# A change to a kernel

A Trainium2 kernel in raw Bass. Each change is traced through the code before it is run; then its result is given, and at the end why.

## The inputs

From the reference program:

~~~python
D_MODEL = 1024
BATCH = 1
SEQ = 256
DEPTH = 2
N_HEADS = 16
N_KV_GROUPS = 2
HEADS_PER_GROUP = N_HEADS // N_KV_GROUPS
HEAD_DIM = 64
N_KV_PARTS = 6
N_BRANCH = 3
L_CMP = 32
STRIDE_CMP = 16
L_SLC = 64
N_SEL = 16
WINDOW = 512
Q_CHUNK = 64
CONV_WIDTH = 31
FFN_HIDDEN = -(-(8 * D_MODEL) // (3 * 256)) * 256
EPS = 1e-6
NEG = -1e30
FORCE = 1e9
DEPTH_2 = 1
N_MEM = 256
D_MIX = D_MODEL
ML_HEADS = 4
ML_DH = D_MIX // 2 // ML_HEADS
ML_W = ML_HEADS * ML_DH
ML_CHUNK = 64
CONV_W = 4
FX_HEADS = 8
FX_DH = (D_MIX - ML_W) // FX_HEADS
FX_W = FX_HEADS * FX_DH
Q_BLOCK = 128
X_HEADS = 4
X_DH = D_MODEL // X_HEADS
D_FF = 4 * D_MODEL
IN_SIZES = (2 * ML_W, ML_W, ML_W, ML_HEADS, ML_HEADS, FX_W, FX_W, FX_W, FX_HEADS)
IN_COLS = 4 * ML_W + 2 * ML_HEADS + 3 * FX_W + FX_HEADS
_drawn_inputs = setup_inputs
def setup_inputs(seed=0):
    out = dict(first_inputs(seed))
    for name, value in second_inputs(seed + 1).items():
        if name != "x":
            out[name + "_2"] = value
    return out
def setup_inputs(seed=0):
    import zlib
    import numpy as np
    out = dict(_drawn_inputs(seed))
    spreads = {}
    factors = {'a_ln_b': 3.12,
     'cmp_pos_k': 8.0,
     'b_norm': 4.921,
     'ml_conv_b_2': 8.0,
     'ml_b_i_2': 64.0,
     'ml_b_f_2': 34.936,
     'fx_b_f_2': 26.168,
     'ln_x_2': 5.077,
     'ln_mem_2': 3.583}
    for name, (base, spread) in spreads.items():
        noise = np.random.default_rng([zlib.crc32(name.encode()), seed]).standard_normal(out[name].shape)
        drawn = base * np.exp(spread * noise) if base else spread * noise
        out[name] = __import__('jax').numpy.asarray(drawn.astype(out[name].dtype))
    for name, factor in factors.items():
        out[name] = (out[name] * factor).astype(out[name].dtype)
    return out
~~~

## The kernel

This version passes the check below. Parts that the changes do not touch are left out, as marked.

~~~python
from contextlib import ExitStack
import concourse.bass as bass
from concourse import mybir
F32 = mybir.dt.float32
F32R = mybir.dt.float32r
ACT = mybir.ActivationFunctionType
ALU = mybir.AluOpType
AX = mybir.AxisListType
P = 128
S, D = 256, 1024
TT = S // P
KT = D // P
# ... lines 13 to 18 left out
HEADS, GROUPS, DH = 16, 2, 64
NCMP = 15
MLH, MLD = 4, 128
FXH = 8
XH = 4
D_FF = 4 * D
# ... lines 25 to 31 stand in the diff
        ("ml_conv_b_2", 8), ("ln_x_2", 8), ("ln_mem_2", 8), ("ln2_2", 8)]
CONV, FFN0, NSA, FFN1, MID, IN2, MEM, CROSS, FF, LAST = range(10)
def build_kernel(nc, a, out):
# ... lines 35 to 40 left out
    with ctx:
# ... lines 42 to 45 left out
        def sem(name):
            return ctx.enter_context(nc.semaphore(name))
# ... lines 48 to 51 left out
        xn = halves("xn", [P, KT, S])
        ffa = halves("ffa", [P, 4, S])
        act = sb("act", [P, 7184])
        actf = act[:, :]
# ... lines 56 to 58 left out
        vf = v[:, :, :].rearrange("p a b -> p (a b)")
        qT = sb("qT", [P, KT, S])
        qTf = qT[:, :, :].rearrange("p a b -> p (a b)")
# ... lines 62 to 99 left out
        bank = [ctx.enter_context(nc.psum_tensor(f"bank{i}", [P, 512], F32)) for i in range(8)]
        def weights_of(i):
            return pt[:, i % 4, :] if i % 4 < 2 else scaled[:, i % 4 - 2, :]
# ... lines 103 to 108 stand in the diff
        pos = ptf[0:32, 256:512]
        pw2_row = qT[0:1, 0:4, :].rearrange("p a b -> p (a b)")
        QUAD, NQ = 32, P // 32
        ROUNDS, SPAN = 8, S + 28
        CONV_DVE = [0, 1]
        CONV_PE = [2, 3, 4, 5, 6, 7]
        RING = 3
        u_rows = nc.dram_tensor("u_rows", (KT, P, PAD + S), F32, kind="Internal").ap()
        quad_u = actf[:, 0:RING * NQ * SPAN].rearrange("p (r a x) -> p r a x", a=NQ, x=SPAN)
        at = RING * NQ * SPAN
        quad_w = actf[:, at:at + RING * NQ * ROUNDS * QUAD].rearrange("p (r a j c) -> p r a j c", a=NQ, j=ROUNDS, c=QUAD)
        quad_taps = ptf[:, 512:512 + NQ * KT * ROUNDS].rearrange("p (a f j) -> p a f j", a=NQ, f=KT)
        quad_one = ptf[:, 768:768 + QUAD]
        window = ptf[:, 0:2 * 32 * 2 * NCMP].rearrange("p (b l g n) -> p b l g n", b=2, l=32, g=GROUPS)
        BIAS = 416
        biases = actf[:, 0:HEADS * BIAS].rearrange("p (h c) -> p h c", c=BIAS)
        k2 = vf[:, 0:1024].rearrange("p (g b k) -> p g b k", g=GROUPS, b=2)
        vtok = vf[:, 1024:1536].rearrange("p (t b c) -> p t b c", t=TT, b=2)
        memk = actf[:, 0:2048].rearrange("p (f m) -> p f m", m=S)
        memv = actf[:, 2048:4096].rearrange("p (t c) -> p t c", t=TT)
        MLV = MLD + 1
        mlv = actf[:, 4096:4096 + TT * MLH * MLV].rearrange("p (t h c) -> p t h c", t=TT, c=MLV)
        mlo = actf[:, 5136:6160].rearrange("p (t c) -> p t c", t=TT)
        fxv = actf[:, 6160:7184].rearrange("p (t c) -> p t c", t=TT)
        row = scaled[0:FXH, :, :].rearrange("p a b -> p (a b)").rearrange("p (r t) -> p r t", t=S)
        memraw = actf[:, 0:2048].rearrange("p (t n) -> p t n", t=TT)
        uf = u[:, :, :].rearrange("p a b -> p (a b)")
# ... lines 136 to 142 stand in the diff
        cmp_hid = u[0:DH, 5:7, PAD:PAD + S].rearrange("p g (e j o n) -> p g e j o n", e=2, j=4, o=2)
        cmp_hid_g = u[0:DH, 5:7, PAD:PAD + S].rearrange("p g (e c) -> p g e c", e=2)
# ... lines 145 to 207 left out
        window_ready = sem("window_ready")
        cmp_zero = sem("cmp_zero")
        cmp_score = sem("cmp_score")
        cmp_shifted = sem("cmp_shifted")
        cmp_exp = sem("cmp_exp")
        cmp_weighed = sem("cmp_weighed")
        kv_dve = sem("kv_dve")
        kv_act = sem("kv_act")
# ... lines 216 to 221 stand in the diff
        exp_done = sem("exp_done")
        dve_link = sem("dve_link")
# ... lines 224 to 231 left out
        o_ready = sem("o_ready")
# ... lines 233 to 254 left out
        chunks, chunk_of, freed, is_split, used_cols = [], {}, [], [], []
        def chunk(stage, parts, by=None, to_split=True, cols=SLOT):
# ... lines 257 to 265 left out
        def wide(stage, w, start, width, by=None):
# ... lines 267 to 301 left out
        wide("gates", a["b_w_in"][0], D, 48, (q_done, 1))
        for c in range(4):
            wide("q", a["b_w_in"][0], 256 * c, 256, (q_done, c + 2))
        residual("b_out", a["b_w_out"][0], 8)
# ... lines 306 to 323 left out
        for c in range(4):
            wide("xq", a["w_xq_2"][0], 256 * c, 256, (q_done, 5 + c + 1))
# ... lines 326 to 337 left out
        def splitter(emit):
            at = [0]
            def through(c):
                while at[0] <= min(c, len(chunks) - 1):
                    if is_split[at[0]]:
                        emit(at[0], nth[at[0]])
                    at[0] += 1
            return through
        stage_before = {FFN0: "pw2", NSA: "ffn0_out", FFN1: "b_out", MID: "ffn1_out", CROSS: "out2",
# ... lines 347 to 349 left out
        turning = [CONV, FFN0, NSA, FFN1, IN2, MEM, CROSS, FF]
        gains = {CONV: [("a_norm", 0)], FFN0: [("ffn_norm", 0)], NSA: [("kv_norm", 0), ("b_norm", 0)],
                 FFN1: [("ffn_norm", 8)], IN2: [("ln1_2", 0)], MEM: [("ln_mem_2", 0)],
# ... lines 353 to 357 left out
        h_order = [FFN0, NSA, FFN1, MID, IN2, CROSS, FF, LAST]
        residuals = [FFN0, NSA, FFN1, MID, CROSS, FF, LAST]
# ... lines 360 to 371 left out
        diag_order = [CONV, FFN0, NSA, FFN1, IN2, MEM]
        r_order = [FFN0, NSA, FFN1, IN2]
        added = {FFN0: FFN0, NSA: NSA, FFN1: FFN1, IN2: MID, CROSS: CROSS, FF: FF}
# ... lines 375 to 430 left out
        def _(pool):
# ... lines 432 to 484 left out
            for k in (NSA, FFN1, MID, IN2):
# ... lines 486 to 498 left out
        def _(sc):
# ... lines 500 to 509 left out
            def square(k, src, t, ready):
                sc.wait_ge(*ready)
# ... lines 512 to 529 left out
            def take_hi(k, which=0, ns=range(4)):
                name, off = gains[k][which]
                for n in ns:
                    if which == 0:
                        sc.wait_ge(turned, 4 * turning.index(k) + n + 1)
                    for kt in (2 * n, 2 * n + 1):
                        g = col[name] + off + kt
                        x = nc.scalar.activation(xn[0][:, kt, :], bank[n][:, S * (kt % 2):S * (kt % 2) + S], ACT.Copy,
# ... lines 538 to 558 left out
            for ft in range(KT):
# ... lines 560 to 563 left out
                nc.scalar.activation(softf[:, S * (ft % 4):S * (ft % 4) + S], bank[ft % 4][:, S:2 * S], ACT.Sigmoid,
                                     bias=vecT[:, col["a_pw1_b"] + 8 + ft:col["a_pw1_b"] + 9 + ft]
# ... lines 566 to 577 left out
            for n, ft in enumerate(CONV_PE):
                sc.wait_ge(quad_done, n + 1)
                nc.scalar.activation(v[:, ft, :], bank[4 + n % 4][:, 0:S], ACT.Identity,
                                     bias=vecT[:, col["a_dw_b"] + ft:col["a_dw_b"] + ft + 1]
                                     ).then_inc(conv_out, 1)
            for j in range(2):
                sc.wait_ge(centred, j + 1)
                nc.scalar.activation(actf[:, D * j:D * j + D], vf[:, D * j:D * j + D],
                                     ACT.Square).then_inc(squared, 1)
            sc.wait_ge(stat_done, 2)
            nc.scalar.activation(softf[:, 0:S], bank[1][:, 0:S], ACT.Sqrt, bias=eps_col[:, :]).then_inc(std_ready, 1)
            for ft in range(KT):
                sc.wait_ge(normed, ft // 2 + 1)
                nc.scalar.activation(v[:, ft, :], v[:, ft, :], ACT.Silu,
                                     bias=vecT[:, col["a_ln_b"] + ft:col["a_ln_b"] + ft + 1],
                                     scale=vecT[:, col["a_ln_g"] + ft:col["a_ln_g"] + ft + 1]
                                     ).then_inc(silu_ready, 1)
            def ffn_act(which):
                stage = f"ffn{which}"
                def hidden_hi(ft):
# ... lines 598 to 601 left out
                    nc.scalar.activation(ffa[0][:, ft % 4, :], ptf[:, b], ACT.Copy).then_inc(ffa_hi, 1)
# ... lines 603 to 615 left out
            def nsa_exp(i):
                s = scores_of(i)
                sc.wait_ge(shifted, i + 1)
                for n, piece in enumerate(NSA_PIECES):
                    x = nc.scalar.activation(s[:, piece], s[:, piece], ACT.Exp, scale=-1.0,
                                             bias=nmax[:, i % 2, n:n + 1], accum_out=rsum[:, i % 2, n:n + 1])
                x.then_inc(exp_done, 1)
            def cmp_exps(g):
                sc.wait_ge(cmp_shifted, g + 1)
                part = cmp_s[:, :, P * g:P * g + P]
                nc.scalar.activation(part, part, ACT.Exp, scale=DH ** -0.5).then_inc(cmp_exp, 1)
# ... lines 627 to 633 left out
            for g in range(GROUPS):
                for e in range(2):
                    at = (2 + g) * NCMP
                    x = nc.scalar.activation(cmp_hid[:, g, e, :, e, 0:NCMP], bank[7][0:DH, at:at + NCMP].unsqueeze(1)
                                             .broadcast_to([DH, 4, NCMP]), ACT.Silu)
            x.then_inc(kv_act, 1)
            sc.wait_ge(q_done, 1)
            for t in range(TT):
# ... lines 642 to 652 stand in the diff
                        d = slice(DH * e, DH * e + DH)
                        nc.scalar.activation(cmp_k[d, :, e, 0:NCMP], bank[7][d, 64:64 + GROUPS * NCMP]
                                             .rearrange("p (g n) -> p g n", g=GROUPS), ACT.Copy)
                    nc.scalar.activation(cmp_v[:, :, :], bank[7][:, S:2 * S].rearrange("p (g c) -> p g c", g=GROUPS),
                                         ACT.Copy).then_inc(kv_act, 1)
            def nsa_evac(i):
# ... lines 659 to 662 left out
                if i in CMP_TURN:
                    nc.scalar.activation(cmp_t[:, CMP_TURN.index(i), P:S], bank[5][:, 384:512], ACT.Copy)
                nc.scalar.activation(dst[:, 384:768], bank[5][:, 0:384], ACT.Copy).then_inc(pt_act, 1)
# ... lines 666 to 672 stand in the diff
                    if i + 2 < HEADS:
# ... lines 674 to 681 stand in the diff
            mem_src = a["mem_2"][0].rearrange("(t p) n -> p t n", p=P)
            sc.dma_start(memraw, mem_src).then_inc(mem_loaded, 16)
            sc.dma_start(gain_row[:, :], a["final_norm"].rearrange("(a n) -> a n", a=1)
                         .broadcast_to([P, D])).then_inc(gains_loaded, 16)
            boundary(FFN1)
            diagonals_of(FFN1)
# ... lines 688 to 728 left out
            def mlstm_exp(i):
                sc.wait_ge(ml_shift, i + 1)
                w = soft[:, i % 2, :]
                nc.scalar.activation(w[:, 0:S], w[:, 0:S], ACT.Exp, bias=rcol[:, 0, i:i + 1])
                nc.scalar.activation(w[:, S:3 * P], w[:, S:3 * P], ACT.Exp,
                                     bias=rcol[:, 1, i:i + 1]).then_inc(ml_exp, 1)
# ... lines 735 to 743 left out
            def fx_exp(i):
                n, s = HEADS + i, soft[:, i % 3, :]
                sc.wait_ge(shifted, n + 1)
                nc.scalar.activation(s[:, 0:P], s[:, 0:P], ACT.Exp, scale=-1.0, bias=nmax[:, i % 2, 0:1],
                                     accum_out=rsum[:, i % 2, 0:1])
                nc.scalar.activation(s[:, P:3 * P], s[:, P:3 * P], ACT.Exp, scale=-1.0,
                                     bias=nmax[:, i % 2, 1:2],
# ... lines 751 to 762 left out
            for i in range(FXH):
# ... lines 764 to 766 left out
                if i % 2 == 0 and i:
                    out_hi(HEADS + i, ffa[0][:, i // 2 - 1, :], bank[1 + 2 * ((i // 2 - 1) % 2)][:, 0:S])
# ... lines 769 to 771 left out
            out_hi(HEADS + FXH, ffa[0][:, 3, :], bank[3][:, 0:S])
            for t in range(TT):
                sc.wait_ge(ml_turned, t + 1)
                nc.scalar.activation(xn[0][:, 0:MLH, tok(t)], bank[4 + t][:, :].rearrange("p (h c) -> p h c", h=MLH),
                                     ACT.Copy).then_inc(o_hi, 1)
            boundary(CROSS)
            def x_exp(i):
                n = HEADS + FXH + i
                sc.wait_ge(shifted, n + 1)
                for t in range(TT):
                    x = nc.scalar.activation(soft[:, i % 2, S * t:S * t + S], bank[4 + i % 2][:, S * t:S * t + S],
                                             ACT.Exp, scale=rx[:, t:t + 1], bias=nmax[:, i % 2, 2 + t:3 + t],
                                             accum_out=rsum[:, i % 2, t:t + 1])
                x.then_inc(exp_done, 1)
            for b in range(4):
# ... lines 787 to 790 left out
                sc.wait_ge(q_done, 6 + b)
# ... lines 792 to 796 left out
                x.then_inc(q_ready, 1)
# ... lines 798 to 803 left out
            def x_out_hi(i):
                out_hi(HEADS + FXH + i + 1, xn[0][:, 2 * i:2 * i + 2, :].rearrange("p f t -> p (f t)"), bank[i][:, :])
# ... lines 806 to 813 left out
            for g in range(D_FF // S):
# ... lines 815 to 826 left out
                nc.scalar.activation(ffa[0][:, 2 * (g % 2):2 * (g % 2) + 2, :].rearrange("p f t -> p (f t)"),
# ... lines 828 to 832 left out
        def _(ve):
# ... lines 834 to 838 left out
            def less_hi(dst, src, hi):
                return nc.vector.tensor_tensor(dst, src, hi.bitcast(F32), ALU.subtract)
            def split(c, m):
                ve.wait_ge(split_hi, m + 1)
                n, (hi, lo) = used_cols[c], split_slot[m % SPLITS]
                less_hi(lo[:, 0:n], raw[c % RAWS][:, 0:n], hi[:, 0:n]).then_inc(split_lo, 1)
            through = splitter(split)
            def take(k, which=0, ns=range(4)):
                name, off = gains[k][which]
                for n in ns:
                    ve.wait_ge(xn_hi, xn_before[k] + 4 * which + n + 1)
                    for kt in (2 * n, 2 * n + 1):
                        g = col[name] + off + kt
                        x = nc.vector.scalar_tensor_tensor(
                            out=xn[1][:, kt, :], in0=bank[n][:, S * (kt % 2):S * (kt % 2) + S],
                            scalar=vecT[:, g:g + 1], in1=xn[0][:, kt, :].bitcast(F32),
# ... lines 855 to 886 left out
            def copy_rows(k):
                ve.wait_ge(r_turned, r_order.index(k) + 1)
                link(nc.vector.tensor_copy(rows_r, bank[7][:, 0:S]))
            def by_rows_r(dst, src, f):
                return nc.vector.tensor_tensor(dst, src, rows_r.unsqueeze(1).broadcast_to([P, f, S]), ALU.mult)
# ... lines 892 to 969 left out
            for j in range(2):
                ve.wait_ge(squared, j + 1)
                x = nc.vector.tensor_tensor(actf[:, D * j:D * j + 512], actf[:, D * j:D * j + 512],
                                            actf[:, D * j + 512:D * j + D], ALU.add)
# ... lines 974 to 977 left out
            link(nc.vector.tensor_tensor(actf[:, 0:512], actf[:, 0:512], actf[:, D:D + 512], ALU.add))
            nc.vector.tensor_tensor(actf[:, 0:S], actf[:, 0:S], actf[:, S:2 * S], ALU.add).then_inc(squares_summed, 1)
# ... lines 980 to 985 left out
            def silu_halves(g):
                ve.wait_ge(silu_ready, 2 * g + 2)
                part = (slice(None), slice(2 * g, 2 * g + 2))
                nc.vector.tensor_copy(xn[0][part], v[part]).then_inc(silu_hi, 1)
                ve.wait_ge(silu_hi, g + 1)
                less_hi(xn[1][part], v[part], xn[0][part]).then_inc(silu_lo, 1)
# ... lines 992 to 997 left out
            def glu(which):
                stage = f"ffn{which}"
                def hidden(ft):
# ... lines 1001 to 1005 left out
                    less_hi(ffa[1][:, ft % 4, :], ptf[:, b], ffa[0][:, ft % 4, :]).then_inc(ffa_ready, 1)
                for ft in range(FT):
                    through(chunk_of[stage + "_in"][ft] + 2)
                    if ft == 0:
                        copy_rows((FFN0, FFN1)[which])
                    ve.wait_ge(up_done, UP0[stage] + ft + 1)
                    nc.vector.tensor_tensor(softf[:, S * (ft % 4):S * (ft % 4) + S], bank[ft % 4][:, 0:S], rows_r,
# ... lines 1013 to 1022 left out
            for b in range(2):
                x = nc.vector.tensor_tensor(kvs[:, b, :], bank[(4, 7)[b]][:, S * b:S * b + S], rows_r, ALU.mult)
            link(x)
            for b in range(2):
                kv = kvs[:, b, :].rearrange("p (n l) -> p l n", l=16)
                for part in range(2):
                    ls = slice(16 * part, 16 * part + 16)
                    for g in range(GROUPS):
                        half = slice(DH * g, DH * g + DH)
# ... lines 1032 to 1037 stand in the diff
            for half in range(2):
                for g in range(GROUPS):
                    part = slice(DH * g, DH * g + DH)
                    nc.vector.tensor_tensor(k2[DH * half:DH * half + DH, g, :, :],
                                            bank[5][part, :].rearrange("p (b k) -> p b k", b=2),
                                            rows_r[part, :].unsqueeze(1).broadcast_to([DH, 2, S]),
                                            ALU.mult).then_inc(kv_dve, 1)
            through(chunk_of["q"][1])
            for t in range(TT):
                nc.vector.tensor_scalar(vtok[:, t, :, :].rearrange("p b c -> p (b c)"), bank[6][:, S * t:S * t + S],
                                        rstd[:, TT * NSA + t:TT * NSA + t + 1], None, ALU.mult).then_inc(kv_dve, 1)
            def q_scaled(b):
                ve.wait_ge(q_done, b + 2)
                by_rows_r(qT[:, 2 * b:2 * b + 2, :], bank[Q_BANK[b]][:, :].rearrange("p (f t) -> p f t", f=2),
                          2).then_inc(q_ready, 1)
            through(chunk_of["q"][2])
            ve.wait_ge(gates_done, 1)
            ve.wait_ge(consts_built, 9)
            link(nc.vector.tensor_scalar(gates[:, 0, 0:HEADS], gates[:, 0, 0:HEADS], valid[:, 0:1], None, ALU.mult))
            gate_of = gates[:, :, :].rearrange("p t (b h) -> p t b h", b=3)
# ... lines 1058 to 1065 stand in the diff
                if i >= 4:
                    ve.wait_ge(p_turned, i - 3)
                for n, piece in enumerate(NSA_PIECES):
                    t, branch = n // 2, n % 2
                    if t == 0:
                        src, bias = bank[i % 2][:, piece], biases[:, i, 0:P]
                    else:
                        src, bias = bank[2 + i % 2][:, S * branch:S * branch + S], biases[:, i, P:3 * P]
                    x = nc.vector.tensor_tensor_reduce(out=scores_of(i)[:, piece], in0=src, in1=bias,
                                                       scale=-DH ** -0.5, scalar=3e38, op0=ALU.add, op1=ALU.min,
                                                       accum_out=nmax[:, i % 2, n:n + 1])
                x.then_inc(shifted, 1)
# ... lines 1078 to 1091 left out
            def nsa_evac(i):
# ... lines 1093 to 1095 left out
                dst = weights_of(i)
                if i in CMP_TURN:
                    nc.vector.tensor_copy(cmp_t[:, CMP_TURN.index(i), 0:P], bank[4][:, 384:512])
                nc.vector.tensor_copy(dst[:, 0:384], bank[4][:, 0:384]).then_inc(pt_dve, 1)
            def nsa_out(ft):
                ve.wait_ge(o_hi, ft + 1)
                less_hi(xn[1][:, ft, :], bank[6 + ft % 2][:, 0:S], xn[0][:, ft, :]).then_inc(o_ready, 1)
            def nsa_normed(i):
                nsa_inverse(i)
                nsa_coef(i)
                nsa_weigh(i)
            def cmp_shift(g):
# ... lines 1108 to 1114 stand in the diff
                top = cmp_stat[:, g, 0:16].rearrange("p (t h) -> p t h", t=TT)
                link(nc.vector.tensor_reduce(top, s, AX.X, ALU.max))
                nc.vector.tensor_tensor(s, s, top.unsqueeze(3).broadcast_to([P, TT, 8, 16]),
                                        ALU.subtract).then_inc(cmp_shifted, 1)
            def cmp_weigh(g):
                ve.wait_ge(cmp_exp, g + 1)
                s = cmp_s[:, :, P * g:P * g + P].rearrange("p t (h n) -> p t h n", n=16)
                total = cmp_stat[:, g, 16:32].rearrange("p (t h) -> p t h", t=TT)
                share = cmp_stat[:, 2 + g, 0:16].rearrange("p (t h) -> p t h", t=TT)
                link(nc.vector.tensor_reduce(total, s, AX.X, ALU.add))
                link(nc.vector.reciprocal(share, total))
# ... lines 1126 to 1146 stand in the diff
                if p:
# ... lines 1148 to 1153 stand in the diff
            glu(1)
            boundary(IN2, of=FFN1)
# ... lines 1156 to 1164 left out
            for group in range(2):
                for b in (2 * group, 2 * group + 1):
                    through(chunk_of["ml_qk"][b] + 2)
                    ve.wait_ge(in2_done, b + 1)
                    if b == 0:
                        nc.vector.tensor_tensor(u[:, 0, PAD:PAD + S], bank[0][:, 0:S], rows_r, ALU.mult)
                        x = nc.vector.tensor_tensor(u[:, 1, PAD:PAD + S], bank[7][:, S:2 * S], rows_r, ALU.mult)
# ... lines 1172 to 1200 left out
            for b in range(4):
                through(chunk_of["fx_q"][0] + b + 2)
                ve.wait_ge(in2_done, 7 + b)
                by_rows_r(qT[:, 2 * b:2 * b + 2, :], bank[b][:, :].rearrange("p (f t) -> p f t", f=2),
# ... lines 1205 to 1308 left out
            def fx_out(j):
                ve.wait_ge(o_hi, HEADS // 2 + j + 1)
                less_hi(ffa[1][:, j, :], bank[1 + 2 * (j % 2)][:, 0:S], ffa[0][:, j, :]).then_inc(o_ready, 1)
# ... lines 1312 to 1334 left out
            for t in range(TT):
                ve.wait_ge(o_hi, HEADS // 2 + FXH // 2 + t + 1)
                less_hi(xn[1][:, 0:MLH, tok(t)], bank[4 + t][:, :].rearrange("p (h c) -> p h c", h=MLH),
                        xn[0][:, 0:MLH, tok(t)]).then_inc(ml_ready, 1)
# ... lines 1339 to 1349 left out
            def x_out(i):
                ve.wait_ge(o_hi, HEADS // 2 + FXH // 2 + TT + i + 1)
                less_hi(xn[1][:, 2 * i:2 * i + 2, :].rearrange("p f t -> p (f t)"), bank[i][:, :],
                        xn[0][:, 2 * i:2 * i + 2, :].rearrange("p f t -> p (f t)")).then_inc(o_ready, 1)
# ... lines 1354 to 1370 left out
            for g in range(D_FF // S):
# ... lines 1372 to 1374 left out
                if g == 0:
                    for j in range(2):
                        at = slice(S * j, S * j + S)
                        x = nc.vector.scalar_tensor_tensor(out=ptf[:, at], in0=bank[(0, 7)[j]][:, at], scalar=0.0,
                                                           in1=softf[:, at], op0=ALU.max, op1=ALU.mult)
# ... lines 1380 to 1386 left out
                less_hi(ffa[1][f].rearrange("p f t -> p (f t)"), ptf[:, b],
                        ffa[0][f].rearrange("p f t -> p (f t)")).then_inc(ffa_ready, 1)
# ... lines 1389 to 1398 left out
        def _(te):
            mm = nc.tensor.matmul
            turn_of = [0]
            def weights(stage, n, k, unsplit=False):
                c = chunk_of[stage][n]
                assert c == turn_of[0]
                turn_of[0] += 1
                if not is_split[c]:
                    te.wait_ge(raw_loaded[c % RAWS], loads_through(c))
                    return c, raw[c % RAWS]
                te.wait_ge(*lo_count(c))
                return c, [kn(s, used_cols[c] // k, k) for s in split_slot[nth[c] % SPLITS]]
            def used(c, x):
                x.then_inc(freed[c][0], 1)
            def mm3(dst, left, right, start, stop):
                mm(dst, left[0], right[0], start=start, stop=False)
                mm(dst, left[0], right[1], start=False, stop=False)
                return mm(dst, left[1], right[0], start=False, stop=stop)
# ... lines 1417 to 1419 left out
            def turn(k, src=h):
                idx = turning.index(k)
                for t in range(TT):
                    te.wait_ge(root_diag_ready, TT * diag_order.index(k) + t + 1)
                    for kt in range(KT):
                        x = mm(bank[kt // 2][:, S * (kt % 2) + P * t:S * (kt % 2) + P * t + P],
                               src[:, t, P * kt:P * kt + P], root_diag[:, t, :], start=True, stop=True)
                        if t == TT - 1 and kt % 2:
                            x.then_inc(turned, 1)
            def turn_half(k, half):
                for t in range(TT):
                    te.wait_ge(h_ready, h_part(added[k], t, half))
                    for kt in range(4 * half, 4 * half + 4):
                        x = nc.tensor.transpose(bank[kt // 2][:, S * (kt % 2) + P * t:S * (kt % 2) + P * t + P],
                                                h[:, t, P * kt:P * kt + P], ident[:, :])
                        if t == TT - 1 and kt % 2:
# ... lines 1436 to 1441 left out
            def first_pair(k, stage, b):
                c, w = weights(stage, 0, KT)
                for half in range(2):
                    for j in range(2):
                        for kt in range(4 * half, 4 * half + 4):
                            if j == 0 and kt % 2 == 0:
                                te.wait_ge(xn_ready, xn_before[k] + kt // 2 + 1)
                            x = mm3(bank[(b, 7)[j]][:, S * j:S * j + S], part(w, ALL, kt, slice(P * j, P * j + P)),
                                    part(xn, ALL, kt, ALL), kt == 0, kt == KT - 1)
                        if half == j == 0:
                            turn_half(k, 1)
                used(c, x)
            def features(dst, w, c0, ready=None):
                for kt in range(KT):
                    if ready is not None and kt % 2 == 0:
                        te.wait_ge(xn_ready, ready + kt // 2 + 1)
                    x = mm3(dst, part(w, ALL, kt, slice(c0, c0 + P)), part(xn, ALL, kt, ALL),
                            kt == 0, kt == KT - 1)
                return x
            def tokens(dst, w, cols, t, k0=0, k1=KT, first=True, ready=None, left=None):
                for kt in range(k0, k1):
                    if ready:
                        te.wait_ge(*ready(kt))
                    x = mm3(dst, part(left, ALL, kt - k0, tok(t)) if left else part(xn, ALL, kt, tok(t)),
                            part(w, ALL, kt - k0, cols),
                            kt == 0 and first, kt == KT - 1)
                return x
            def feature_pair(stage, n, b, before=None, ready=None):
                c, w = weights(stage, n, KT)
                if before:
                    te.wait_ge(*before)
                for j in range(2):
                    x = features(bank[b][:, S * j:S * j + S], w, P * j, ready if j == 0 else None)
                used(c, x)
            def by_token(stage, n, b0, b1, each=None):
                for half in range(2):
                    c, w = weights(stage, n + half, 4)
                    for t, b in enumerate((b0, b1)):
                        x = tokens(bank[b][:, :], w, ALL, t, 4 * half, 4 * half + 4)
                        if half and each:
                            x.then_inc(each, 1)
                    if not (half and each):
                        used(c, x)
            def residual_product(stage, following, bias=False, ready=None, free=None, heads_in=None):
                for col_half in range(2):
                    for half in range(2):
                        c, w = weights(stage, 2 * col_half + half, 4)
                        for t in range(TT):
                            dst = bank[4 + 2 * t + col_half][:, :]
                            if t and free and col_half == half == 0:
                                te.wait_ge(*free)
                            if bias and half == 0:
                                mm(dst, ones[0:1, :], pw2_row[0:1, 512 * col_half:512 * col_half + 512],
                                   start=True, stop=False)
                            x = tokens(dst, w, ALL, t, 4 * half, 4 * half + 4, first=not bias,
                                       ready=ready if col_half == 0 and t == 0 else None,
                                       left=heads_in if half else None)
                            if half:
                                x.then_inc(acc_done, 1)
                        if half == 0:
                            used(c, x)
                            if col_half:
                                turn_half(following, 0)
            def down(stage, g, count, ready, following):
                c, w = weights(stage, g, 2)
                te.wait_ge(ffa_ready, ready)
                for t, half in ends(added.get(following, LAST)):
                    if following and 2 * g + 2 == count and t == half == 1:
                        turn_half(following, 0)
                    for q in range(2):
                        kt = 2 * g + q
                        x = mm3(bank[4 + 2 * t + half][:, :], part(ffa, ALL, kt % 4, tok(t)),
                                part(w, ALL, q, slice(512 * half, 512 * half + 512)),
                                kt == 0, kt == count - 1)
                    if kt == count - 1:
                        x.then_inc(acc_done, 1)
                if 2 * g + 2 < count:
                    used(c, x)
# ... lines 1520 to 1580 left out
            mm(bank[1][:, 0:S], mean_w[:, :], actf[:, 0:S], start=True, stop=True).then_inc(stat_done, 1)
            te.wait_ge(small_loaded, 16 * 6)
            residual_product("pw2", FFN0, bias=True, ready=lambda kt: (silu_lo, kt // 2 + 1))
            def ffn(k, which, following):
                stage = f"ffn{which}"
                first_pair(k, stage + "_in", 0)
                for g in range(FC + 1):
# ... lines 1588 to 1594 left out
                    if g:
                        down(stage + "_out", g - 1, FT, FT * which + 2 * g, following)
# ... lines 1597 to 1600 left out
            c, w = weights("kv", 2, KT)
            for t in range(TT):
                x = tokens(bank[6][:, S * t:S * t + S], w, ALL, t)
            used(c, x)
            te.wait_ge(window_ready, 8)
            for b in range(2):
                c, w = weights("phi", b, 1)
# ... lines 1608 to 1610 left out
                           window[:, b, l, :, :].rearrange("p g n -> p (g n)"), start=l == 0, stop=l == 31)
                used(c, x)
            lanes = [slice(0, DH), slice(DH, P)]
# ... lines 1614 to 1619 stand in the diff
                for e in range(2):
# ... lines 1621 to 1630 stand in the diff
            te.wait_ge(xn_ready, xn_before[NSA] + 8)
            c, w = weights("gates", 0, KT)
# ... lines 1633 to 1646 stand in the diff
                    te.wait_ge(kv_act, 1)
                    te.wait_ge(kv_dve, 4)
# ... lines 1649 to 1652 left out
                    for g in range(GROUPS):
                        for e in range(2):
                            at = S + P * g + DH * e
                            x = mm(bank[7][:, at:at + DH], cmp_hid_g[:, g, e, :], phi2[:, 1, :],
                                   start=True, stop=True)
                    x.then_inc(phi_done, 1)
            def nsa_turn(i):
# ... lines 1660 to 1665 left out
                if i in CMP_TURN:
                    g = CMP_TURN.index(i)
# ... lines 1668 to 1670 left out
                for b, at, src in turns:
                    x = nc.tensor.transpose(bank[b][:, at:at + P], s[:, src:src + P], ident[:, :])
                x.then_inc(p_turned, 1)
            def nsa_pv(p):
                te.wait_ge(pt_dve, 2 * p + 2)
# ... lines 1676 to 1683 stand in the diff
                w = [weights_of(2 * p + e) for e in range(2)]
                for b in range(2):
                    for e in range(2):
                        mm(dst[e], vtok[:, 0, b, d], w[e][:, 384 * b:384 * b + S], start=b == 0, stop=False)
                    for e in range(2):
                        mm(dst[e][:, P:S], vtok[:, 1, b, d], w[e][:, 384 * b + S:384 * b + 384],
# ... lines 1690 to 1701 stand in the diff
            nsa_pv(HEADS // 2 - 1)
            residual_product("b_out", FFN1, ready=lambda kt: (o_ready, kt + 1), free=(o_ready, HEADS // 2 - 1))
            ffn(FFN1, 1, IN2)
            first_pair(IN2, "ml_qk", 0)
            for b in range(1, 4):
                feature_pair("ml_qk", b, b)
                if b == 2:
# ... lines 1709 to 1717 left out
            c, w = weights("rows", 0, KT)
            for t in range(TT):
                x = tokens(bank[6][:, 16 * t:16 * t + 16], w, ALL, t)
            used(c, x)
# ... lines 1722 to 1728 left out
            for b in range(3):
                feature_pair("xkv_k", b, XKV_BANK[b], ready=xn_before[MEM] if b == 0 else None)
# ... lines 1731 to 1763 left out
            def memory_values(n):
                half, t = n // 2 % 2, n % 2
# ... lines 1766 to 1769 left out
                if t == 0:
                    now[:] = weights("xkv_v", n // 2, 4)
                c, w = now
                x = tokens(bank[4 + t][:, :], w, ALL, t, 4 * half, 4 * half + 4)
                if half:
                    x.then_inc(xkv_done, 1)
                elif t:
                    used(c, x)
            now = [None, None]
            def fx_score(i):
# ... lines 1780 to 1786 left out
                for t, cols, keys in ((0, slice(0, P), slice(0, P)), (1, slice(P, 3 * P), slice(0, S))):
                    mm(s[:, cols], qT[e, j, tok(t)], qT[e, 4 + j, keys], start=True, stop=False)
# ... lines 1789 to 1803 left out
            def fx_pv(i):
                n, j = HEADS + i, i // 2
                te.wait_ge(pt_act, n + 1)
                if i % 2 == 0 and j >= 2:
                    te.wait_ge(o_ready, HEADS // 2 + j - 1)
# ... lines 1809 to 1828 left out
            residual_product("out2", CROSS, ready=lambda kt: (ml_ready, TT) if kt < MLH else (o_ready, HEADS // 2 + kt - 3),
                             heads_in=ffa)
            def x_score(i):
                if i >= 2:
                    te.wait_ge(exp_done, HEADS + FXH + i - 1)
                for t in range(TT):
                    for k in range(2):
                        x = mm(bank[4 + i % 2][:, S * t:S * t + S], qT[:, 2 * i + k, tok(t)],
                               memk[:, 2 * i + k, :], start=k == 0, stop=k == 1)
# ... lines 1838 to 1844 stand in the diff
                    feature_pair("xq", b, b)
                else:
# ... lines 1847 to 1857 left out
            def x_pv(i):
                te.wait_ge(pt_act, HEADS + FXH + i + 1)
                for half in range(2):
                    at = S * i + P * half
                    for k in range(2):
# ... lines 1863 to 1869 stand in the diff
                x_turn(i)
                if i:
                    x_pv(i - 1)
            x_pv(XH - 1)
            residual_product("xo", FF, ready=lambda kt: (o_ready, HEADS // 2 + FXH // 2 + kt // 2 + 1))
# ... lines 1875 to 1898 left out
~~~

## The check

Each version is built for the chip and then run in the instruction-level simulator with its race detector on. The run must end, and the outputs must be finite and agree with the reference within bounds. A version can fail by a data race, a semaphore race, a deadlock, NaN or inf, wrong values, a read of memory that it has not written, or a refusal by the build. The simulator fills memory that was never written with NaN and refuses most reads of bytes that still belong to an earlier tile.

## Change 1, to the kernel above

~~~diff
--- before.py
+++ after.py
@@ -25,7 +25,7 @@
 RAWS, SPLITS = 4, 3
 SLOT = 2048
 XSCALE = (D // XH) ** -0.5
-Q_BANK = [0, 1, 4, 5]
+Q_BANK = [5, 4]
 XKV_BANK = [0, 1, 2, 6, 4, 5, 4, 5]
 VECS = [("a_norm", 8), ("a_pw1_b", 16), ("a_dw_b", 8), ("a_ln_g", 8), ("a_ln_b", 8),
         ("kv_norm", 8), ("b_norm", 8), ("ffn_norm", 16), ("final_norm", 8), ("ln1_2", 8),
@@ -103,6 +103,7 @@
         def scores_of(i):
             return soft[:, i % 4, :] if i % 4 < 3 else gain_row[:, 0:800]
         rows_r = softf[:, 2048:2048 + S]
+        rows_q = vf[:, 1536:1536 + S]
         kvs = vf[:, 1536:2048].rearrange("p (b t) -> p b t", b=2)
         vecs = ptf[:, 0:P]
         taps = vf[0:TAPS + TAPS2, 0:D]
@@ -136,7 +137,7 @@
         num = uf[:, 1024:1024 + TT * MLH * MLV].rearrange("p (i c) -> p i c", c=MLV)
         mlsq = uf[:, 0:TT * MLH * MLD].rearrange("p (i c) -> p i c", c=MLD)
         NSA_PIECES = [slice(0, 128), slice(128, 256), slice(288, 544), slice(544, 800)]
-        CMP_TURN = [1, 5]
+        CMP_TURN = [1, 9]
         cmp_t = u[:, 0:2, PAD:PAD + S]
         cmp_v = u[:, 2, PAD:PAD + S].rearrange("p (g c) -> p g c", g=GROUPS)
         cmp_s = u[:, 3:5, PAD:PAD + S]
@@ -216,6 +217,7 @@
         phi_done = sem("phi_done")
         q_done = sem("q_done")
         q_ready = sem("q_ready")
+        q_part = sem("q_part")
         gates_done = sem("gates_done")
         score_done = sem("score_done")
         shifted = sem("shifted")
@@ -642,11 +644,8 @@
                 x = nc.scalar.activation(gates[:, t, :], bank[4][:, 48 * t:48 * t + 48], ACT.Sigmoid,
                                          scale=rstd[:, TT * NSA + t:TT * NSA + t + 1])
             x.then_inc(gates_done, 1)
-            for b in range(4):
-                through(min(chunk_of["q"][b] + 2, chunk_of["q"][3] + 1))
-                if b == 3:
-                    nsa_exp(0)
-                    cmp_exps(0)
+            for b in range(2):
+                through(chunk_of["q"][b] + 2)
                 if b == 0:
                     sc.wait_ge(phi_done, 3)
                     for e in range(2):
@@ -666,7 +665,9 @@
             def out_hi(pv, dst, src):
                 sc.wait_ge(pv_done, pv)
                 nc.scalar.activation(dst, src, ACT.Copy).then_inc(o_hi, 1)
+            nsa_exp(0)
             nsa_exp(1)
+            cmp_exps(0)
             for p in range(HEADS // 2):
                 for i in (2 * p, 2 * p + 1):
                     nsa_evac(i)
@@ -674,8 +675,12 @@
                         nsa_exp(i + 2)
                     if i % 2 == 0 and p:
                         out_hi(2 * p, xn[0][:, p - 1, :], bank[6 + (p - 1) % 2][:, 0:S])
-                    if i == 1:
+                    if i == 5:
+                        through(chunk_of["b_out"][0])
+                    if i == 7:
                         cmp_exps(1)
+                    if i == 11:
+                        through(chunk_of["b_out"][1])
             out_hi(HEADS, xn[0][:, HEADS // 2 - 1, :], bank[7][:, 0:S])
             through(chunk_of["b_out"][2])
             sc.wait_ge(shifted, HEADS)
@@ -1032,6 +1037,7 @@
                         nc.vector.tensor_tensor(window[half, b, ls, g, :], kv[half, :, part:part + NCMP],
                                                 posT[half, b, ls].unsqueeze(2).broadcast_to([DH, 16, NCMP]),
                                                 ALU.add).then_inc(window_ready, 1)
+            nc.vector.tensor_copy(rows_q, rows_r)
             ve.wait_ge(kv_done, 3)
             take(NSA, 1)
             through(chunk_of["q"][0])
@@ -1058,8 +1064,6 @@
             q_scaled(0)
             through(chunk_of["q"][3])
             q_scaled(1)
-            through(chunk_of["q"][3] + 1)
-            q_scaled(2)
             def nsa_shift(i):
                 ve.wait_ge(score_done, i + 1)
                 ve.wait_ge(bias_built, i + 1)
@@ -1108,7 +1112,7 @@
                 ve.wait_ge(cmp_score, g + 1)
                 ve.wait_ge(bias_built, 8 * g + 8)
                 s = cmp_s[:, :, P * g:P * g + P].rearrange("p t (h n) -> p t h n", n=16)
-                x = nc.vector.tensor_tensor(s, bank[6 + g][:, 0:S].rearrange("p (t h n) -> p t h n", t=TT, n=16),
+                x = nc.vector.tensor_tensor(s, bank[6 + g][:, S * g:S * g + S].rearrange("p (t h n) -> p t h n", t=TT, n=16),
                                             biases[:, 8 * g:8 * g + 8, 3 * P:3 * P + 32]
                                             .rearrange("p h (t n) -> p t h n", t=TT), ALU.add)
                 link(x)
@@ -1126,21 +1130,28 @@
                 link(nc.vector.tensor_tensor(share, share, gate_of[:, :, 0, 8 * g:8 * g + 8], ALU.mult))
                 nc.vector.tensor_tensor(s, s, share.unsqueeze(3).broadcast_to([P, TT, 8, 16]),
                                         ALU.mult).then_inc(cmp_weighed, 1)
+            def part_scaled(n):
+                ve.wait_ge(*((q_done, 4 + n // 2) if n % 2 else (q_part, 1 + n // 2)))
+                nc.vector.tensor_tensor(qT[:, 4 + n, :], bank[6 + (n + 1) % 2][:, S:2 * S], rows_q,
+                                        ALU.mult).then_inc(q_ready, 1)
             nsa_shift(0)
+            nsa_shift(1)
+            part_scaled(0)
+            nsa_normed(0)
             cmp_shift(0)
-            q_scaled(3)
-            nsa_shift(1)
-            nsa_normed(0)
-            cmp_weigh(0)
             for p in range(HEADS // 2):
                 if 2 * p + 2 < HEADS:
                     nsa_shift(2 * p + 2)
                 if p == 0:
-                    cmp_shift(1)
+                    cmp_weigh(0)
                 nsa_evac(2 * p)
-                if p == 1:
+                if p == 4:
                     cmp_weigh(1)
                 nsa_normed(2 * p + 1)
+                if p < 3:
+                    part_scaled(p + 1)
+                if p == 3:
+                    cmp_shift(1)
                 if 2 * p + 3 < HEADS:
                     nsa_shift(2 * p + 3)
                 nsa_evac(2 * p + 1)
@@ -1148,6 +1159,10 @@
                     nsa_out(p - 1)
                 if 2 * p + 2 < HEADS:
                     nsa_normed(2 * p + 2)
+                if p == 3:
+                    through(chunk_of["b_out"][0])
+                if p == 6:
+                    through(chunk_of["b_out"][1])
             nsa_out(HEADS // 2 - 1)
             through(chunk_of["b_out"][2])
             boundary(FFN1)
@@ -1614,6 +1629,8 @@
             def nsa_score(p):
                 if p:
                     te.wait_ge(shifted, 2 * p)
+                if p >= 4:
+                    te.wait_ge(q_ready, p - 1)
                 g = p // (HEADS // GROUPS // 2)
                 for e in range(2):
                     mm(bank[e][:, 0:2 * P], qT[lanes[e], p, 0:P], k2[lanes[e], g, :, 0:P], start=True, stop=True)
@@ -1621,10 +1638,10 @@
                     mm(bank[2 + e][:, :], qT[lanes[e], p, P:S], k2[lanes[e], g, :, :].rearrange("p b k -> p (b k)"),
                        start=True, stop=True).then_inc(score_done, 1)
             def cmp_scores(g):
-                te.wait_ge(q_ready, 2 * g + 2)
+                te.wait_ge(q_ready, 4 * g + 2)
                 for p in range(4 * g, 4 * g + 4):
                     for t in range(TT):
-                        at = P * t + 32 * (p % 4)
+                        at = S * g + P * t + 32 * (p % 4)
                         x = mm(bank[6 + g][:, at:at + 32], qT[:, p, tok(t)],
                                cmp_k[:, g, :, :].rearrange("p e n -> p (e n)"), start=True, stop=True)
                 x.then_inc(cmp_score, 1)
@@ -1633,14 +1650,19 @@
             for t in range(TT):
                 x = tokens(bank[4][:, 48 * t:48 * t + 48], w, ALL, t)
             used(c, x)
-            for b in range(4):
-                if b == 3:
-                    te.wait_ge(q_ready, 2)
-                    te.wait_ge(kv_act, 2)
-                    te.wait_ge(kv_dve, 6)
-                    nsa_score(0)
-                    cmp_scores(0)
-                if b == 2:
+            def q_features(n):
+                if n % 2 == 0:
+                    at_q[:] = weights("q", 2 + n // 2, KT)
+                c, w = at_q
+                x = features(bank[6 + (n + 1) % 2][:, S:2 * S], w, P * (n % 2))
+                if n % 2:
+                    used(c, x)
+                else:
+                    x.then_inc(q_part, 1)
+            at_q = [None, None]
+            te.wait_ge(kv_dve, 4)
+            for b in range(2):
+                if b == 1:
                     te.wait_ge(gates_done, 1)
                 feature_pair("q", b, Q_BANK[b])
                 if b == 0:
@@ -1676,8 +1698,10 @@
                 te.wait_ge(pt_act, 2 * p + 2)
                 if p >= 2:
                     te.wait_ge(o_ready, p - 1)
-                else:
-                    te.wait_ge(cmp_shifted, p + 1)
+                if p < 3:
+                    te.wait_ge(q_ready, p + 4)
+                if p == 3:
+                    te.wait_ge(cmp_shifted, 2)
                 g = p // (HEADS // GROUPS // 2)
                 d = slice(DH * g, DH * g + DH)
                 dst = [bank[6 + p % 2][lanes[e], 0:S] for e in range(2)]
@@ -1690,12 +1714,27 @@
                            start=False, stop=False)
                 j = slice(32 * (p % 4), 32 * (p % 4) + 32)
                 mm(bank[6 + p % 2][:, 0:S], cmp_v[j, g, :], cmp_t[j, g, :], start=False, stop=True).then_inc(pv_done, 2)
-            cmp_scores(1)
+            te.wait_ge(q_ready, 1)
+            te.wait_ge(kv_dve, 6)
+            nsa_score(0)
+            te.wait_ge(kv_act, 2)
+            q_features(0)
             nsa_score(1)
+            cmp_scores(0)
             for p in range(HEADS // 2):
                 nsa_turn(2 * p)
                 if p:
                     nsa_pv(p - 1)
+                if p == 0:
+                    te.wait_ge(cmp_shifted, 1)
+                elif p == 1:
+                    te.wait_ge(q_ready, 3)
+                elif p < 4:
+                    te.wait_ge(o_ready, p - 1)
+                if p < 3:
+                    q_features(p + 1)
+                if p == 3:
+                    cmp_scores(1)
                 nsa_turn(2 * p + 1)
                 if p + 2 < HEADS // 2:
                     nsa_score(p + 2)
@@ -1838,7 +1877,7 @@
                 x.then_inc(score_done, 1)
             for b in range(4):
                 if b == 3:
-                    te.wait_ge(q_ready, 6)
+                    te.wait_ge(q_ready, 8)
                     x_score(0)
                     x_score(1)
                 if b:
@@ -1863,7 +1902,7 @@
                         x = mm(bank[i][:, S * half:S * half + S], memv[:, k, at:at + P],
                                pt[:, i % 2, S * k:S * k + S], start=k == 0, stop=k == 1)
                 x.then_inc(pv_done, 1)
-            te.wait_ge(q_ready, 8)
+            te.wait_ge(q_ready, 10)
             for i in range(XH):
                 if i + 2 < XH:
                     x_score(i + 2)
~~~

### Trace

1. The hunks in order.
 - `Q_BANK` becomes `[5, 4]`, and `rows_q` is new at `vf` columns 1536:1792.
 - `CMP_TURN` becomes `[1, 9]`, and semaphore `q_part` is new.
 - ACT: two q trips instead of four. `nsa_exp(0)`, `nsa_exp(1)`, `cmp_exps(0)` come after them, `cmp_exps(1)` sits at i = 7, and b_out splits go inside the loop.
 - DVE: `rows_r` is copied to `rows_q`, and `q_scaled(2)` and `q_scaled(3)` go. `cmp_shift` reads columns `S * g`. `part_scaled(n)` is new, and the cmp calls move.
 - PE: `nsa_score` gets a `q_ready` wait, `cmp_scores` gets new columns and a new count, and q chunks 0 and 1 come up front. `q_features(n)` for n = 0..3 spreads chunks 2 and 3 over the head loop, part 0 just before it, in banks 7, 6, 7, 6, columns 256:512. `nsa_pv` waits change.
 - CROSS waits on `q_ready` go 6 to 8 and 8 to 10.

2. `rows_q`: who writes it before the first read? DVE copies `rows_r` to `vf` 1536:1792 after the window adds read `kvs` from those bytes, in one in-order queue. `k2` ends at 1024 and `vtok` at 1536, so nothing printed in this stage overwrites it. Its first reader is `part_scaled(0)`, with two `q_scaled` and two `nsa_shift` instructions between, so the copy does not directly precede its reader. `rows_r` lies in `soft` slot 2, which is why a copy is needed once `nsa_shift(2)` runs.

3. Counts of `q_ready`: `q_scaled(0)`, `q_scaled(1)` give 1, 2, and parts 0 to 3 give 3, 4, 5, 6. `nsa_score(4)` waits 3 and `nsa_score(7)` waits 6, matching `qT` blocks 4 and 7. `cmp_scores(0)` waits 2 and `cmp_scores(1)` waits 6. The total grows from 4 to 6, so the CROSS values rise by 2. `q_done`: gates 1, chunks 0 to 3 give 2 to 5; `part_scaled(1)` waits 4 and `part_scaled(3)` waits 5. `q_part` counts 1 and 2 for parts 0 and 2. These agree.

4. Is the early use of banks 5 and 4 guarded? Bank 5 held the keys read into `k2` with four `kv_dve` increments, and `te.wait_ge(kv_dve, 4)` stands before the loop. Bank 4 held the gates, read by ACT, and `te.wait_ge(gates_done, 1)` stands before b = 1. Both close.

5. Banks 6 and 7. `q_features(0)` writes bank 7 after `kv_act` 2, when ACT has copied `cmp_k` and `cmp_v` out. `q_features(1)` writes bank 6 after `cmp_shifted` 1, when `cmp_shift(0)` has read bank 6 columns 0:256. `nsa_pv(0)` writes bank 6 after `q_ready` 4, past part 1's read. `q_features(2)` writes bank 7 after `q_ready` 3. `nsa_pv(1)` waits 5. `q_features(3)` writes bank 6 after `o_ready` 1, past both readers of `nsa_pv(0)`'s result, since `nsa_out(0)` follows `out_hi`. `nsa_pv(2)` waits 6. `cmp_scores(1)` writes bank 7 after `o_ready` 2, and `nsa_pv(3)` waits `cmp_shifted` 2. A `first_mm` clears a whole bank in its quadrants, by the Trainium skill's page "PSUM — Partial Sum Buffer", but each group ends on PE before the next begins in the same quadrants of that bank. The banks are clean.

6. Can the loop deadlock? DVE p = 0 reaches `part_scaled(1)` after `nsa_evac(0)`; PE issues `q_features(1)` after turn 0 and `cmp_shifted` 1, both available. DVE p = 1 `part_scaled(2)` needs PE past `nsa_pv(0)`, which needs evacuations 0 and 1 and `q_ready` 4, all from p = 0. DVE p = 2 `part_scaled(3)` needs PE past `nsa_pv(1)`, which needs evacuations 2 and 3 and `q_ready` 5, and it needs `o_ready` 1, all of these from p = 1. DVE p = 3 `cmp_shift(1)` needs `o_ready` 2, from p = 2. No cycle shows in the printed waits.

7. `CMP_TURN` 9: turn 9 falls at p = 4. DVE p = 4 runs `cmp_weigh(1)` before `nsa_normed(9)`; its `cmp_exp` 2 comes from ACT i = 7, after `cmp_shifted` 2 from DVE p = 3. `nsa_pv(4)` is the first user of `cmp_t` block 1, at PE p = 5. In order.

8. What does `q_features` read besides weights? `features` uses `part(xn, ALL, kt, ALL)` for kt = 0..7, so both `xn` halves, all blocks. Who else writes `xn` in the loop? ACT: `out_hi(2 * p, xn[0][:, p - 1, :], ...)` from p = 1. DVE: `nsa_out(p - 1)` writes `xn[1][:, p - 1, :]`. Before the change all four q chunks were multiplied ahead of the head loop; now parts 1, 2 and 3 lie inside it.

9. First trips on PE. p = 0: turn 0, `q_features(1)`, turn 1, `nsa_score(2)`. No `pv_done` yet, so `xn` is intact. p = 1: turn 2, `nsa_pv(0)` raising `pv_done` to 2, then a wait on `q_ready` 3, already met, then `q_features(2)`. ACT at i = 2 does `nsa_evac(2)`, `nsa_exp(4)` and `out_hi(2, xn[0][:, 0, :], ...)`, which waits `pv_done` 2.

10. Does another ACT wait hold that write back until `q_features(2)` has read? `nsa_exp(4)` waits `shifted` 5; `nsa_shift(4)` uses `nsa_score(2)`, issued at PE p = 0. The evacuation concerns turn 2, issued before `nsa_pv(0)` (its wait lines are left out). Part 2's `q_ready` 5 is not waited for by `out_hi`. In the other direction, `q_features(2)` waits for no `o_hi`. So the PE read of `xn[0][:, 0, :]` and the ACT write of the same bytes are unordered; the engines run independently, as the page "Trainium Architecture — The Big Picture" states.

11. Trip p = 2: `nsa_pv(1)` raises `pv_done` to 4, then `te.wait_ge(o_ready, 1)`, then `q_features(3)`. That wait guarantees that `xn` block 0 already holds the attention output of heads 0 and 1, so feature block 7 is also computed from wrong operands. Block 1 is unordered again, against `out_hi(4)`. At p = 3 no q product remains, and `cmp_scores(1)` reads `qT`, not `xn`.

12. Weighing. Banks, counts and waits for progress hold. The `xn` buffer is reused while q parts 2 and 3 still read it. The unordered pair in step 10 is met first and exists whatever the timing; the wrong values of step 11 come later and would surface only in the comparison. With the race detector on, the forecast is a data race on `xn` between `q_features` and `out_hi`.

Verdict before the run: it fails with a data race (chance of passing: 4 in 100).

### Result

The version failed with a data race.

~~~text
RaceCondition: Single-core race (core 0)
WRITE(v) without proper synchronization with prior op READ(v) which is DVE instruction #261, but this WRITE is only synchronized with DVE instructions through #260.
Prior Instruction I-2478 : DVE TensorTensor wait:S[dve_link]>=9 out=[dt.float32@pt_set:[[2048, 64], [30, 16], [1, 15]]] in=[dt.float32@v_set+1536:[[2048, 64], [1, 16], [16, 15]], dt.float32@posT_set:[[64, 64], [1, 16], [0, 15]]] op=AluOpType.add  update:S[window_ready]++1
Current Instruction I-2486 : DVE TensorCopy out=[dt.float32@v_set+1536:[[2048, 128], [1, 256]]] in=[dt.float32@soft_set+2048:[[2400, 128], [1, 256]]] 
~~~

## Trying a fix

The message names two DVE instructions on `v_set` from 1536. I-2478, #261, is a window add reading `kvs`; I-2486 is the new `rows_q` copy, synchronized only through #260. Two `b`, two `part` and two groups make eight adds, I-2478 to I-2485, each raising `window_ready`; DVE waits for none before the copy overwrites their source. Step 2 took queue order for completion. The copy set it off; a wait for `window_ready` 8 there covers all eight and keeps `rows_q`.

Steps 8 to 11 hold a second fault: `q_features(2)` and `q_features(3)` read `xn` after `nsa_pv(0)` releases `out_hi`. Both must precede it, with bank reads ordered. Parts 1 and 2 then fit trip 0, part 3 trip 1, and `nsa_pv(0)` waits `q_ready` 6.

~~~diff
--- before.py
+++ after.py
@@ -1038,4 +1038,5 @@
                                                 posT[half, b, ls].unsqueeze(2).broadcast_to([DH, 16, NCMP]),
                                                 ALU.add).then_inc(window_ready, 1)
+            ve.wait_ge(window_ready, 8)
             nc.vector.tensor_copy(rows_q, rows_r)
             ve.wait_ge(kv_done, 3)
@@ -1149,6 +1150,8 @@
                     cmp_weigh(1)
                 nsa_normed(2 * p + 1)
-                if p < 3:
-                    part_scaled(p + 1)
+                if p < 2:
+                    part_scaled(2 * p + 1)
+                if p == 0:
+                    part_scaled(2)
                 if p == 3:
                     cmp_shift(1)
@@ -1699,6 +1702,6 @@
                 if p >= 2:
                     te.wait_ge(o_ready, p - 1)
-                if p < 3:
-                    te.wait_ge(q_ready, p + 4)
+                if p == 0:
+                    te.wait_ge(q_ready, 6)
                 if p == 3:
                     te.wait_ge(cmp_shifted, 2)
@@ -1724,15 +1727,16 @@
             for p in range(HEADS // 2):
                 nsa_turn(2 * p)
+                if p == 0:
+                    te.wait_ge(cmp_shifted, 1)
+                    q_features(1)
+                    te.wait_ge(q_ready, 3)
+                    q_features(2)
+                elif p == 1:
+                    te.wait_ge(q_ready, 4)
+                    q_features(3)
                 if p:
                     nsa_pv(p - 1)
-                if p == 0:
-                    te.wait_ge(cmp_shifted, 1)
-                elif p == 1:
-                    te.wait_ge(q_ready, 3)
-                elif p < 4:
-                    te.wait_ge(o_ready, p - 1)
-                if p < 3:
-                    q_features(p + 1)
                 if p == 3:
+                    te.wait_ge(o_ready, 2)
                     cmp_scores(1)
                 nsa_turn(2 * p + 1)
~~~

All eight window reads finish before the copy, and every q product precedes the first `pv_done`, so `out_hi` cannot touch `xn` too soon. Waiting for `q_ready` 6 could deadlock, but DVE reaches part 3 before `nsa_evac(3)`, with turn 2 already issued. The total stays 6, so the CROSS counts hold. Left-out waits in `nsa_turn` and left-out uses of `v` are the main risk; a pass is likelier than not. Chance of passing: 75 in 100.

The patched version passed the check.

The run confirms that the two mends together pass the check; it was not run on a chip. The `window_ready` wait cures the fault for the check, and no run proves the `xn` hunks alone. "their source" is too wide: four of the eight adds, those of `b` 0, read the overwritten columns. "Both must precede it" is too: early outputs could go elsewhere. Given up: q products in trip 2 and their overlap with attention outputs.

## Why change 1 failed

The rule comes from the message: for a write over bytes that an earlier DVE instruction reads, the checker does not count that read as finished by queue order; a wait or an explicit drain has to cover it. The body of `link` is left out; the wait for `dve_link` on I-2478 in the message suggests that the kernel's `link(...)` calls follow that habit. Before the change nothing printed in this stage wrote the `kvs` bytes after the window adds, so no such wait was needed.

For this pair a chip is likely unharmed (not run). Four b = 1 adds, reading 1792:2048, lie between the last overlapping read and the copy, and the Trainium skill's page "PSUM — Partial Sum Buffer" gives VectorE's queue as a strict FIFO.

On a chip. Only the checker objects to this; by the code and the pages no harm to the result on a chip follows (not run).

The trace in hindsight. The outcome was reached by a wrong cause. Step 2 met the deciding pair and closed it with "in one in-order queue". Step 12 is false in "is met first": the reported DVE pair comes earlier, before the head loop.

The `xn` race of steps 8 to 11 follows from the printed lines, but no run reported it. The patched version lacks it, since `q_features(3)` now precedes `nsa_pv(0)`. Its pass does not settle the bank and deadlock doubts of the failing version, whose order in the head loop was different and whose run stopped earlier.

To carry over. When a change parks a new value in a buffer whose old contents earlier instructions of the same engine still read, look for a semaphore wait that covers those reads, since here the checker did not accept DVE's queue order.
